# A change to a kernel

A Trainium2 kernel in raw Bass. Each change is traced through the code before it is run; then its result is given, and at the end why.

## The inputs

From the reference program:

~~~python
D_MODEL = 1024
BATCH = 1
SEQ = 512
DEPTH = 2
GRID_W = 64
CTX_LEN = 256
N_MIXERS = 4
EPS = 1e-6
ROPE_BASE = 10000.0
FOURIER_GROUPS = 8
DIFF_HEADS = 8
DIFF_HEAD_DIM = 64
DIFF_Q_BLOCK = 128
SSD_D_INNER = 2 * D_MODEL
SSD_HEAD_DIM = 64
SSD_HEADS = SSD_D_INNER // SSD_HEAD_DIM
SSD_STATE = 128
SSD_GROUPS = 8
SSD_CONV = 5
SSD_CONV_DIM = SSD_D_INNER + 2 * SSD_GROUPS * SSD_STATE
SSD_IN_DIM = SSD_D_INNER + SSD_CONV_DIM + 2 * SSD_HEADS
HGRN_HEAD_DIM = 128
HGRN_HEADS = D_MODEL // HGRN_HEAD_DIM
SCAN_CHUNK = 64
PEER_HEADS = 8
PEER_N_KEYS = 128
PEER_EXPERTS = PEER_N_KEYS ** 2
PEER_KEY_DIM = 256
PEER_TOPK = 16
PEER_BLOCK = 128
kernel_name = "hybrid_prefix_dit_fnet_diffattn_ssd_hgrn2_peer"
_drawn_inputs = setup_inputs
def setup_inputs(seed: int = 0) -> dict:
    key = jax.random.key(seed)
    ks = iter(jax.random.split(key, 40))
    D = D_MODEL
    def nrm(shape, scale):
        return jax.random.normal(next(ks), shape, jnp.float32) * scale
    def n_of(kind):
        return len(range(kind, DEPTH, N_MIXERS))
    nA, nB, nC, nD = n_of(0), n_of(1), n_of(2), n_of(3)
    dt0 = jnp.exp(jax.random.uniform(next(ks), (nC, 2, SSD_HEADS), jnp.float32,
                                     math.log(1e-3), math.log(1e-1)))
    return {
        "x": nrm((BATCH, SEQ, D), 1.0),
        "c": nrm((BATCH, D), 1.0),
        "ctx": nrm((BATCH, CTX_LEN, D), 1.0),
        "c_ctx": nrm((D,), 1.0),
        "w_mod": nrm((DEPTH, D, 6 * D), 0.5 * D ** -0.5),
        "b_mod": nrm((DEPTH, 6 * D), 0.02),
        "norm_g": 1.0 + nrm((DEPTH, 2, D), 0.02),
        "four_w_out": nrm((nA, D, D), D ** -0.5),
        "diff_w_in": nrm((nB, D, 3 * D), D ** -0.5),
        "diff_lam": nrm((nB, 4, DIFF_HEAD_DIM), 0.1),
        "diff_norm_g": 1.0 + nrm((nB, 2 * DIFF_HEAD_DIM), 0.02),
        "diff_w_out": nrm((nB, D, D), D ** -0.5),
        "ssd_w_in": nrm((nC, D, SSD_IN_DIM), D ** -0.5),
        "ssd_conv_w": nrm((nC, SSD_CONV, SSD_CONV_DIM), SSD_CONV ** -0.5),
        "ssd_conv_b": nrm((nC, SSD_CONV_DIM), 0.02),
        "ssd_a_log": jnp.log(jax.random.uniform(next(ks), (nC, 2, SSD_HEADS), jnp.float32, 1.0, 16.0)),
        "ssd_dt_bias": dt0 + jnp.log(-jnp.expm1(-dt0)),
        "ssd_d": 1.0 + nrm((nC, SSD_HEADS), 0.1),
        "ssd_norm_g": 1.0 + nrm((nC, SSD_D_INNER), 0.02),
        "ssd_w_out": nrm((nC, SSD_D_INNER, D), SSD_D_INNER ** -0.5),
        "hgrn_w_in": nrm((nD, D, 5 * D), D ** -0.5),
        "hgrn_lb": nrm((DEPTH, D), 0.1),
        "hgrn_norm_g": 1.0 + nrm((nD, D), 0.02),
        "hgrn_w_out": nrm((nD, D, D), D ** -0.5),
        "peer_wq": nrm((DEPTH, D, PEER_HEADS * PEER_KEY_DIM), D ** -0.5),
        "peer_keys": nrm((DEPTH, PEER_HEADS, 2, PEER_N_KEYS, PEER_KEY_DIM // 2), (PEER_KEY_DIM // 2) ** -0.5),
        "peer_u": nrm((DEPTH, PEER_EXPERTS, D), D ** -0.5),
        "peer_v": nrm((DEPTH, PEER_EXPERTS, D), 0.25),
        "final_g": 1.0 + nrm((D,), 0.02),
    }
def setup_inputs(seed=0):
    import zlib
    import numpy as np
    out = dict(_drawn_inputs(seed))
    spreads = {}
    factors = {'norm_g': 5.468, 'diff_lam': 2.69, 'diff_norm_g': 24.586, 'final_g': 7.412}
    for name, (base, spread) in spreads.items():
        noise = np.random.default_rng([zlib.crc32(name.encode()), seed]).standard_normal(out[name].shape)
        drawn = base * np.exp(spread * noise) if base else spread * noise
        out[name] = __import__('jax').numpy.asarray(drawn.astype(out[name].dtype))
    for name, factor in factors.items():
        out[name] = (out[name] * factor).astype(out[name].dtype)
    return out
~~~

## The kernel

This version passes the check below. Parts that the changes do not touch are left out, as marked.

~~~python
import math
import concourse.bass as bass
from concourse import mybir
P = 128
D = 1024
KD = D // P
SEQ, CTX = 512, 256
LT, CT = SEQ // P, CTX // P
NT = LT + CT
GRID_W = 64
GROUPS = 8
HEADS, HEAD_DIM = 8, 64
# ... lines 13 to 26 left out
EARLY = 4
LATE = 12 - EARLY
IN_STEPS = 5
LATE_SUMS = [1] * 11 + [0, 6, 4, 1, 1, 1]
X_AT = 0
# ... lines 32 to 38 stand in the diff
F_COLS_AT = 17024
F_Z_AT = 20200
F_Z2_AT = 26344
F_MINUS_AT = (27368, 27880)
# ... lines 43 to 52 stand in the diff
F_GA1_AT = 34536
F_WMOD_AT = 36584
F_LATE_PE_AT = (22248, 24296)
F_LOW_AT = (36584, 40680)
F_HIGH_AT = (38632, 42728)
F_SUM_AT = (44776, 36584)
F_YC_AT = 46824
# ... lines 60 to 66 stand in the diff
LATE_A1_AT = 7168
LATE_G1_AT = 9216
LATE_ONES1_AT = 16384
A_COLS_AT = 17536
# ... lines 71 to 90 left out
A_GA1_AT = 50920
# ... lines 92 to 103 left out
PIDENT_AT = 17664
# ... lines 105 to 111 left out
PERS_AT = 52968
ARENA = 56272
def build(nc, x, cc, w_mod0, w_early1, w_late1, b_mod, norm_g, cols, four_w, diff_w_in, diff_lam, diff_g, diff_w_out, peer_wq,
# ... lines 115 to 117 left out
    A = nc.alloc_sbuf_tensor("arena", [P, ARENA], F32)
    PS = nc.alloc_psum_tensor("ps", [P, 8 * 512], F32)
    def at(off, *shape):
        n = 1
        for s in shape:
            n *= s
        v = A[:, off:off + n]
        if len(shape) == 2:
            v = v.rearrange("p (a b) -> p a b", b=shape[1])
        if len(shape) == 3:
            v = v.rearrange("p (a b c) -> p a b c", b=shape[1], c=shape[2])
        return v
    def bank(b, n=512):
        return PS[:, b * 512:b * 512 + n]
    X = at(X_AT, NT, D)
    ident_sb = at(PIDENT_AT, P)
    pers = at(PERS_AT, 232)
    silu_c = pers[:, 0:16].rearrange("p (k s) -> p k s", s=2)
    c_in = pers[:, 16:32]
    ssq = pers[:, 32:40]
    rstd = pers[:, 40:48]
    lam = pers[:, 48:56]
    eps = pers[:, 56:57]
    neg_max = pers[:, 64:68]
# ... lines 142 to 148 stand in the diff
        if name not in sems:
            sems[name] = nc.alloc_semaphore(name)
        return sems[name]
    def wait(eng, name, value):
        if not (isinstance(value, int) and value <= 0):
            eng.wait_ge(sem(name), value)
    def mod_row(base, kind, stream):
        return at(base + kind * 2 * D + stream * D, D)
    def late_streams(i):
# ... lines 158 to 163 stand in the diff
        kind, half = ch // 2, ch % 2
        if kind == 2:
            return at((F_GA1_AT if i == 0 else A_GA1_AT) + s * D + half * 512, 512)
        return at(MOD2_AT + (kind % 3) * 2 * D + s * D + half * 512, 512)
    def late_bank(i, j, s):
        if i == 0:
            return bank((2 if j in (3, 5) else 4) + s)
        return bank(j % 2 if j < IN_STEPS - 1 else 7 if j < IN_STEPS else 4 if j == IN_STEPS else 1 if j < LATE - 1 else 5)
    def late_weights(i, q):
        if i == 0:
# ... lines 174 to 180 stand in the diff
                    16 * sum(1 for v in range(q + 1) if late_buffer(v) == late_buffer(q)))
# ... lines 182 to 191 stand in the diff
        return at(F_GAIN_AT if i == 0 else LATE_G1_AT, D)
    def late_tables(eng, i):
# ... lines 194 to 204 stand in the diff
            chunk = (w_mod0 if i == 0 else w_late1)[(EARLY if i == 0 else 0) + late_chunk(i, q)]
            wait(eng, n + "used", late_buffer_free(i, q))
            eng.dma_start(late_weights(i, q).rearrange("p k n -> p (k n)"),
                          chunk[:, q % 2 * 2048:q % 2 * 2048 + 2048]).then_inc(late_landed(i, q)[0], 16)
    def late_sum(dve, i, q):
        n = f"m{i}_late_"
# ... lines 211 to 217 stand in the diff
                a, c = late_acc(i, j, s), silu_c[:, k0 + k, s:s + 1]
                if k0 + k == 0:
                    last = nc.vector.tensor_scalar(a, w[:, k, :], c, None, ALU.mult)
                else:
                    last = nc.vector.scalar_tensor_tensor(out=a, in0=w[:, k, :], scalar=c, in1=a,
                                                          op0=ALU.mult, op1=ALU.add)
            if k < KD // 2 - 1:
# ... lines 225 to 231 stand in the diff
        return 8 * IN_STEPS * sum(done[:max(0, s - 1)]) // sum(done)
    def late_ready(j):
        return min(s for s in range(len(STEPS)) if late_share(s) >= 8 * (j + 1))
# ... lines 235 to 237 left out
    def late_one(dve, n):
        j, k, q = n // KD, n % KD, n // 4
        w, a, c = late_weights(1, q)[:, k % 4, :], late_acc(1, j, 0), silu_c[:, k, 0:1]
        if k % 4 == 0:
            dve.wait_ge(*late_landed(1, q))
        if k == 0:
            wait(dve, "m1_late_spread", j - 1)
            last = nc.vector.tensor_scalar(a, w, c, None, ALU.mult)
        else:
            last = nc.vector.scalar_tensor_tensor(out=a, in0=w, scalar=c, in1=a, op0=ALU.mult, op1=ALU.add)
        if k % 4 == 3:
            last.then_inc(sem("m1_late_used"), 1)
        last = dve.drain()
        if k == KD - 1:
            last.then_inc(sem("m1_late_sum"), 1)
# ... lines 253 to 277 stand in the diff
            for s in range(late_streams(i)):
                nc.vector.scalar_tensor_tensor(out=late_place(i, ch, s), in0=late_place(i, ch, s), scalar=1.0,
                                               in1=late_gain(i)[:, ch % 2 * 512:(ch % 2 + 1) * 512],
                                               op0=ALU.add, op1=ALU.mult)
# ... lines 282 to 285 left out
    f_ident = at(PIDENT_AT, P)
    f_z = [at(F_Z_AT + D * k, D) for k in range(6)] + [at(F_Z2_AT, D)]
    f_dftL = at(F_DFT_L_AT, 768)
    f_dftC = at(F_DFT_C_AT, 2, P)
    f_dftG = at(F_DFT_G_AT, 399)
# ... lines 291 to 297 stand in the diff
    f_spec = at(F_SPEC_AT, 4, 64)
# ... lines 299 to 310 stand in the diff
        n = 4 * P + SPECIAL[2]
        return at(F_AB_AT + 768 * (g % 2) + 64, n + 1)[:, 0:n + 1:n]
    def f_con(g):
        return bank(2, 256)
# ... lines 315 to 320 left out
    def f_even_ps(i):
        return bank((0, 6)[i % 2])
    def f_odd_ps(i):
        return bank((1, 7)[i % 2])
# ... lines 325 to 335 left out
    def f_gain(i):
        return at(F_GA1_AT + PAIRS[ITEMS[i][0]][0] // LT * D, D)[:, f_half(i)]
    xt = x.rearrange("(t p) d -> p t d", p=P)
    def fourier_sp(sp):
        def tiles_in(pair):
            sp.dma_start(X[:, 2 * pair:2 * pair + 2, :], xt[:, 2 * pair:2 * pair + 2, :]).then_inc(sem(f"x_in{pair}"), 16)
        def weights_in(ch):
            sp.dma_start(at(F_WMOD_AT + 4096 * ch, 4096), w_mod0[ch]).then_inc(sem(f"mod_w{ch}"), 16)
        sp.dma_start(c_in, cc).then_inc(sem("c_in"), 16)
        weights_in(0)
        tiles_in(0)
        tiles_in(1)
        weights_in(1)
# ... lines 349 to 357 stand in the diff
        late_load(sp, 0, 0, 3)
        for half in range(2):
            sp.wait_ge(sem("m0_product"), half + 1)
# ... lines 361 to 367 stand in the diff
        pool.wait_ge(sem("m0_product"), EARLY)
        pool.dma_start(f_w64, four_w64).then_inc(sem("w64_in"), 16)
        pool.wait_ge(sem("f_norm"), 2)
        for pair in range(3):
            pool.dma_start(X[:, 2 * pair:2 * pair + 2, :], xt[:, NT + 2 * pair:NT + 2 * pair + 2, :]
                           ).then_inc(sem("x_again"), 16)
        pool.wait_ge(sem("f_token"), GROUPS)
# ... lines 375 to 380 stand in the diff
        nc.gpsimd.memset(YS[:, :, 256 + SPECIAL[2]:256 + SPECIAL[2] + 1], 0.0).then_inc(sem("f_zero"), 1)
    def fourier_act(act):
        act.wait_ge(sem("c_in"), 16)
        nc.scalar.activation(silu_c.rearrange("p k s -> p (k s)"), c_in, ACT.Silu).then_inc(sem("silu"), 1)
        act.wait_ge(sem("eps"), 1)
        for lo, hi in ((0, LT), (LT, NT)):
            for t in range(lo, hi):
                act.wait_ge(sem(f"x_in{t // 2}"), 16)
                nc.scalar.activation(at(F_JUNK_AT, D), X[:, t, :], ACT.Square, accum_out=ssq[:, t:t + 1])
# ... lines 390 to 398 stand in the diff
            nc.scalar.copy(f_spec[:, q, :].rearrange("p (s n) -> p s n", n=32),
                           bank(3)[:, 3 * P:3 * P + 2].unsqueeze(2).to_broadcast([P, 2, 32]))
            last = nc.scalar.copy(YS[:, q, :], bank(6, 3 * P))
            if q == 3:
                nc.scalar.copy(f_c64, bank(7)[0:GROUPS, 0:3 * P])
                last = nc.scalar.copy(f_sp64.rearrange("p (s n) -> p s n", n=32),
                                      bank(7)[0:GROUPS, 3 * P:3 * P + 2].unsqueeze(2).to_broadcast([GROUPS, 2, 32]))
            last.then_inc(sem("f_chan_out"), 1)
        act.wait_ge(sem("f_coef"), 1)
        for g in range(GROUPS):
            act.wait_ge(sem("f_token"), g + 1)
            wait(act, "f_chan", g - 1)
            ab = f_ab(g)
            first = SPECIAL[2]
            nc.scalar.activation(ab[:, 0:4, :], bank(g % 2).rearrange("p (b n) -> p b n", n=P), ACT.Copy,
# ... lines 414 to 417 left out
            nc.scalar.activation(ab[:, 0, 0:1], bank(g % 2, 1), ACT.Identity, scale=f_scale[:, g, 0:1],
                                 bias=f_shift[:, g, 0:1])
            nc.scalar.activation(ab[:, 4, first:first + 1], f_con(g)[:, first:first + 1], ACT.Identity,
                                 scale=f_scale[:, g, 1:2], bias=f_shift[:, g, 1:2]).then_inc(sem("f_parts"), 1)
# ... lines 422 to 424 left out
    def item_out(act, i):
        act.wait_ge(sem("f_out"), i + 1)
        wait(act, "f_parted", i - 2 if i > MIRROR else 0)
        nc.scalar.copy(f_even(i), f_even_ps(i))
        nc.scalar.copy(f_odd(i), f_odd_ps(i)).then_inc(sem("f_evict"), 1)
    def mirror_out(act):
        act.wait_ge(sem("f_out"), MIRROR + 1)
        nc.scalar.copy(f_extra[:, 0:512], f_even_ps(MIRROR)[0:64, :])
# ... lines 433 to 446 stand in the diff
            dve.wait_ge(sem("f_rms"), 1 if lo == 0 else 2)
            nc.vector.reciprocal(rstd[:, lo:hi], rstd[:, lo:hi])
            dve.drain()
            half = (hi - lo) // 2
            for t in range(lo, lo + half):
                nc.vector.tensor_scalar(f_z[t], X[:, t, :], rstd[:, t:t + 1], None, ALU.mult)
            dve.drain()
            for t in range(lo + half, hi):
                nc.vector.scalar_tensor_tensor(out=f_z[t], in0=X[:, t, :], scalar=rstd[:, t:t + 1], in1=f_z[t - half],
                                               op0=ALU.mult, op1=ALU.subtract)
            dve.drain()
            for t in range(lo, lo + half):
                last = nc.vector.scalar_tensor_tensor(out=f_z[t], in0=X[:, t + half, :],
                                                      scalar=rstd[:, t + half:t + half + 1], in1=f_z[t],
                                                      op0=ALU.mult, op1=ALU.add)
            if lo == 0:
                dve.drain()
                nc.vector.tensor_tensor(f_z[6], f_z[0], f_z[1], ALU.subtract)
                dve.drain()
# ... lines 466 to 486 stand in the diff
                                    f_cols[:, GROUPS * c:GROUPS * (c + 1)].unsqueeze(2).to_broadcast([P, GROUPS, 2]),
                                    ALU.add)
        dve.drain()
        nc.vector.scalar_tensor_tensor(out=f_scale, in0=f_scale, scalar=1.0,
                                       in1=f_cols[:, 2 * GROUPS:3 * GROUPS].unsqueeze(2).to_broadcast([P, GROUPS, 2]),
                                       op0=ALU.add, op1=ALU.mult)
        for s, n in enumerate((SEQ, CTX)):
            nc.vector.tensor_scalar(f_shift[:, :, s], f_shift[:, :, s], float(math.sqrt(n / P)), None, ALU.mult)
        dve.drain().then_inc(sem("f_coef"), 1)
        late_sum(dve, 0, 1)
        late_sum(dve, 0, 2)
        late_sum(dve, 0, 3)
        for half in range(2):
            fourier_fold(dve, half)
        late_out(dve, 0, 0)
        for j in range(2, 4):
            late_sum(dve, 0, 2 * j)
# ... lines 504 to 510 stand in the diff
        late_out(dve, 0, 4)
        late_out(dve, 0, 5)
        dve.drain()
    def fourier_fold(dve, half):
        dve.wait_ge(sem(f"wout_in{half}"), 32)
        if half == 0:
            dve.wait_ge(sem("m0_product"), EARLY - 1)
        nc.vector.tensor_tensor(f_sum(half), f_low(half), f_high(half), ALU.add)
# ... lines 519 to 521 left out
    def fourier_first(dve, i):
# ... lines 523 to 525 left out
        nc.vector.tensor_tensor(f_plus, f_even(i), f_odd(i), ALU.add)
        nc.vector.tensor_tensor(f_minus(i), f_even(i), f_odd(i), ALU.subtract).then_inc(sem("f_parted"), 1)
        dve.drain()
        nc.vector.tensor_tensor(f_plus, f_plus, f_gain(i), ALU.mult)
        dve.drain()
        nc.vector.tensor_tensor(X[:, 0, f_half(i)], X[:, 0, f_half(i)], f_plus, ALU.add).then_inc(sem("f_first"), 1)
        dve.drain()
    def fourier_item(dve, i):
        pair = ITEMS[i][0]
        dve.wait_ge(sem("f_evict"), i + 1 if i > MIRROR else MIRROR + 1)
        both = [f_minus(i)]
        if i > MIRROR:
            nc.vector.tensor_tensor(f_plus, f_even(i), f_odd(i), ALU.add)
# ... lines 539 to 541 left out
            both = [f_plus, f_minus(i)]
# ... lines 543 to 546 left out
        for a in both:
            nc.vector.tensor_tensor(a, a, f_gain(i), ALU.mult)
        dve.drain()
        for t, a in zip(PAIRS[pair][2 - len(both):], both):
            nc.vector.tensor_tensor(X[:, t, f_half(i)], X[:, t, f_half(i)], a, ALU.add)
        last = dve.drain()
# ... lines 553 to 580 stand in the diff
                                             (2 * P, 2 * P, 2, 2 * P, True, False), (2 * P, 2 * P, 3, 4 * P, False, True)):
                nc.tensor.matmul(bank(g % 2)[:, o:o + n], f_z[z][:, g * P:(g + 1) * P], f_dftL[:, tab:tab + n],
                                 start=first, stop=end)
            if g >= 2:
# ... lines 585 to 587 left out
            wait(pe, "f_parts", g)
# ... lines 589 to 592 left out
        def channel_transform(g):
            pe.wait_ge(sem("f_parts"), g + 1)
            if g % 2 == 0:
                wait(pe, "f_chan_out", g // 2)
# ... lines 597 to 600 left out
            nc.tensor.matmul(bank(3, 3 * P).rearrange("p (b n) -> p b n", n=64), table, cos, start=not odd, stop=odd == 1)
            nc.tensor.matmul(bank(3)[:, 3 * P:3 * P + 2], table, alone, start=False, stop=odd == 1, skip_group_check=True)
            nc.tensor.matmul(bank(6, 3 * P).rearrange("p (b n) -> p b n", n=64), f_dftG[:, 192 + o:192 + o + P], sine,
                             start=not odd, stop=odd == 1)
            ends = f_dftG[:, 384 + 7 - g:384 + 15 - g]
            nc.tensor.matmul(bank(7)[0:GROUPS, 0:3 * P].rearrange("p (b n) -> p b n", n=64), ends, cos,
                             start=g == 0, stop=g == GROUPS - 1)
# ... lines 608 to 622 stand in the diff
            token_transform(g)
            if g in (4, 7):
                late_spread(pe, 0, (g - 4) // 3)
        for g in range(GROUPS - 2, GROUPS):
            channel_transform(g)
    def fourier_out(pe, i):
# ... lines 629 to 632 left out
        wait(pe, "f_evict", i - 1)
# ... lines 634 to 646 left out
    def late_product(pe):
        pe.wait_ge(sem("m0_late_pe"), 32)
        pe.wait_ge(sem("m0_late_read"), 3)
# ... lines 650 to 655 stand in the diff
        for q in range(4):
            nc.tensor.matmul(out_ps, rows[:, q, :], even[:, q, :], start=(q == 0), stop=False)
        return nc.tensor.matmul(out_ps, ends, f_w64[:, half * 512:half * 512 + 512], start=False, stop=True)
# ... lines 659 to 662 left out
    a_cols = at(A_COLS_AT, 3 * KD)
    a_scale = at(A_COLS_AT + 24, KD, 2)
    a_shift = at(A_COLS_AT + 40, KD, 2)
    a_cols_ps = bank(4, 32)
# ... lines 667 to 685 left out
    def a_tokens(t):
        return at(A_HT_AT[t] if t in FIRST else A_XN2_AT if t == FIFTH else A_HT2_AT, KD, P)
# ... lines 688 to 691 left out
    def beside_sp(sp):
        sp.dma_start(a_cols, cols[1]).then_inc(sem("a_tables_in"), 16)
        for c in range(PRODUCTS):
# ... lines 695 to 700 left out
            sp.dma_start(m_weights(c), w_early1[c]).then_inc(sem(f"mod_w{c}"), 16)
# ... lines 702 to 708 left out
    def mod_product(pe, c):
        pe.wait_ge(sem(f"mod_w{c}"), 32 if c < EARLY else 16)
        wait(pe, "m1_row", c - 1)
        w = m_weights(c).rearrange("p (k n) -> p k n", n=256)
        for k in range(KD):
            last = nc.tensor.matmul(bank(2 + 3 * (c % 2), 256)[0:2, :], silu_c[:, k, :], w[:, k, :],
                                    start=(k == 0), stop=(k == KD - 1))
        last.then_inc(sem("m1_product"), 1)
    def mod_columns(pe):
        pe.wait_ge(sem("m1_row"), PRODUCTS)
        pe.wait_ge(sem("e0_s_read"), NT * PEER_HEADS)
        for b in range(2 * KD):
# ... lines 721 to 723 left out
    def mod_row_out(act, c):
        act.wait_ge(sem("m1_product"), c + 1)
        nc.scalar.copy(a_row(c), bank(2 + 3 * (c % 2), 256)[0:2, :]).then_inc(sem("m1_row"), 1)
    def mod_coefficients(dve):
# ... lines 728 to 730 left out
        for c, dst in enumerate((a_shift, a_scale)):
            last = nc.vector.tensor_tensor(dst, sums[:, c, :, :],
                                           a_cols[:, KD * c:KD * (c + 1)].unsqueeze(2).to_broadcast([P, KD, 2]), ALU.add)
        last.then_inc(sem("m1_cols_read"), 1)
        dve.drain()
        nc.vector.scalar_tensor_tensor(out=a_scale, in0=a_scale, scalar=1.0,
                                       in1=a_cols[:, 2 * KD:3 * KD].unsqueeze(2).to_broadcast([P, KD, 2]),
                                       op0=ALU.add, op1=ALU.mult)
# ... lines 739 to 742 left out
    def token_roots(act, lo, hi):
        nc.scalar.activation(rstd[:, lo:hi], ssq[:, lo:hi], ACT.Sqrt, scale=1.0 / D, bias=eps
                             ).then_inc(sem("a_rms"), 1)
    def token_scale(dve, t, xn):
        nc.vector.tensor_scalar(xn, X[:, t, :], rstd[:, t:t + 1], None, ALU.mult).then_inc(sem("a_norm"), 1)
    def token_turn(pe, i, xn, ps):
        pe.wait_ge(sem("a_norm"), i + 1)
        for k in range(KD):
            last = nc.tensor.transpose(ps[:, k * P:(k + 1) * P], xn[:, k * P:(k + 1) * P], ident_sb)
        last.then_inc(sem("a_tr"), 1)
    def token_out(act, i, t, ps):
        act.wait_ge(sem("a_tr"), i + 1)
        s = t // LT
        for k in range(KD):
            last = nc.scalar.activation(a_tokens(t)[:, k, :], ps[:, k * P:(k + 1) * P], ACT.Identity,
                                        scale=a_scale[:, k, s:s + 1], bias=a_shift[:, k, s:s + 1])
        last.then_inc(sem("a_tr_out"), 1)
    def step_product(pe, i):
# ... lines 761 to 776 left out
        wait(pe, "p_read", i - 1)
        for k in range(KD):
            last = nc.tensor.matmul(bank(2 + i % 2, 256), a_tokens(t)[:, k, :], w[:, k, :],
                                    start=(k == 0), stop=(k == KD - 1))
        last.then_inc(sem("p_mm"), 1)
    def step_turn(pe, i):
        n = turned(i)
        pe.wait_ge(sem("p_rot"), n + 1)
        wait(pe, "p_turn_out", n - 1)
        for q in range(2):
            last = nc.tensor.transpose(bank(4 + n % 2)[:, q * P:(q + 1) * P],
                                       at(A_ROT_AT + 256 * (n % 2), 256)[:, q * P:(q + 1) * P], ident_sb)
        last.then_inc(sem("p_turn"), 1)
    def step_place(act, i):
# ... lines 791 to 794 left out
        nc.scalar.copy(dst[:, t, h0:h0 + 2, :], bank(4 + n % 2, 256).rearrange("p (q n) -> p q n", n=P)
                       ).then_inc(sem("p_turn_out"), 1)
    def step_rotate(dve, i):
        c, t = STEPS[i]
        dve.wait_ge(sem("p_mm"), i + 1)
        src = bank(2 + i % 2, 256)
# ... lines 801 to 804 left out
        wait(dve, "p_turn", n - 1)
# ... lines 806 to 810 left out
        cos = rope_sb[:, t, 0:1, :].to_broadcast([P, 4, 64])
        nc.vector.tensor_tensor(rot.rearrange("p (h d) -> p h d", d=64),
                                src.rearrange("p (h d) -> p h d", d=64), cos, ALU.mult)
# ... lines 814 to 817 left out
        for a in range(2):
            for b in range(2):
                sb_ = sin[:, a, b, :].unsqueeze(1).to_broadcast([P, 4, 16])
                last = nc.vector.tensor_tensor(t4[:, :, a, b, :], s4[:, :, a, 1 - b, :], sb_, ALU.mult)
        last.then_inc(sem("p_read"), 1)
        dve.drain()
        nc.vector.tensor_tensor(rot, rot, tmp, ALU.add).then_inc(sem("p_rot"), 1)
# ... lines 825 to 831 left out
    def beside_pe(pe, u, j):
# ... lines 833 to 836 left out
        if u == SIDE + 2 and j in (4, 7, 10, 13):
# ... lines 838 to 840 left out
            wait(pe, "a_tr_out", i)
# ... lines 842 to 874 left out
    def beside_dve(dve, u, b):
        if u == SIDE + 2 and b == 0:
            mod_coefficients(dve)
        if u == SIDE + 2 and b in (1, 2, 4, 5):
# ... lines 879 to 883 left out
            wait(dve, "a_tr", i)
# ... lines 885 to 902 left out
    turn_ps, o_ps = bank(6, HALF * P), bank(7, P)
# ... lines 904 to 933 left out
    def attention_sp(sp):
        sp.dma_start(lam_in, diff_lam.to_broadcast([P, 256])).then_inc(sem("lam_in"), 16)
# ... lines 936 to 947 left out
    def attention_pe(pe, first_tile_begin, first_tile_rest, second_query):
# ... lines 949 to 970 left out
        def scores(i):
            h, m = UNITS[i]
            place_free(pe, REAL[i] - 2)
            for c, lo, hi in ((0, 0, 4), (1, 0, 2), (1, 2, 6), (0, 4, 6)):
                if (c, lo) == (0, 4):
                    pe.wait_ge(sem("t_shared"), i + 1)
                last = nc.tensor.matmul(by_tile(score_ps(i)[:, c * K + lo * P:c * K + hi * P]),
                                        QT[64 * c:64 * c + 64, m, h, :], KT[64 * c:64 * c + 64, lo:hi, h, :],
                                        start=True, stop=True)
                if (c, lo) == (1, 0):
                    last.then_inc(sem("t_shared"), 1)
            last.then_inc(sem("t_scores"), 1)
        def turn(i, r):
            if r == 0:
                pe.wait_ge(sem("t_diff"), i + 1)
            wait(pe, "t_turn_out", 2 * i + r)
# ... lines 987 to 990 left out
        def mix(i):
            h = UNITS[i][0]
            pe.wait_ge(sem("t_turn_out"), 2 * (i + 1))
            wait(pe, "t_oT", i)
# ... lines 995 to 1025 left out
        late_spread(pe, 1, LATE - 2)
        late_spread(pe, 1, LATE - 1)
    def sum_ps(m):
        return bank((3, 1, 0, 0)[m])[:, HEADS * (m == 3):HEADS * (m == 3) + HEADS]
    def square_sums(pe, m):
# ... lines 1031 to 1033 left out
        for h in range(HEADS):
            last = nc.tensor.matmul(sum_ps(m)[:, h:h + 1], SQ(HEADS * m + h), late_ones(1)[:, 0:1],
                                    start=True, stop=True)
        last.then_inc(sem("t_sum"), 1)
    def root_spread(pe, m):
# ... lines 1039 to 1041 left out
        else:
            pe.wait_ge(sem("t_root"), 5)
            wait(pe, "t_onorm", 2 if m == 3 else 0)
        for h in range(HEADS):
            i = HEADS * m + h
            last = nc.tensor.matmul(spread_ps(m)[:, h * P:(h + 1) * P], roots[:, i:i + 1].to_broadcast([P, P]),
                                    ident_sb, start=True, stop=True)
        last.then_inc(sem("t_spread"), 1)
    def out_norm(dve, m):
        dve.wait_ge(sem("t_spread"), m + 1)
        nc.vector.scalar_tensor_tensor(out=QT[:, m, :, :], in0=QT[:, m, :, :], scalar=subg,
                                       in1=by_tile(spread_ps(m)), op0=ALU.mult, op1=ALU.mult
                                       ).then_inc(sem("t_onorm"), 1)
    def attention_out(pe, m, half):
        if (m, half) == (0, 0):
            pe.wait_ge(sem("wo_in"), 80)
        if (m, half) == (1, 0):
            pe.wait_ge(sem("m1_late_read"), LATE)
# ... lines 1060 to 1069 left out
    def attention_act(act, first_tile, second_copy):
# ... lines 1071 to 1077 left out
        def exponentials(i):
            act.wait_ge(sem("t_max"), i + 1)
            wait(act, "t_diff", i - 1)
            for c in range(2):
                last = nc.scalar.activation(prob(i)[:, c, :], score_ps(i)[:, c * K:(c + 1) * K], ACT.Exp,
                                            scale=scale,
                                            bias=neg_max[:, 2 * (i % 2) + c:2 * (i % 2) + c + 1],
                                            accum_out=total_of(i, c))
            act.drain().then_inc(sem("t_exp"), 1)
        def values_out(i):
            act.wait_ge(sem("t_mix"), i + 1)
            if i % HEADS == 0:
                wait(act, "t_sum", i // HEADS - 1)
            nc.scalar.activation(SQ(i), o_ps, ACT.Square).then_inc(sem("t_sq"), 1)
            nc.scalar.copy(OT(i), o_ps).then_inc(sem("t_oT"), 1)
# ... lines 1093 to 1096 left out
        for p in range(PLACES):
            if p + 1 in REAL:
                exponentials(REAL.index(p + 1))
            if p in REAL:
                i = REAL.index(p)
                wait(act, "t_mix", i - 1)
                for r in range(2):
                    act.wait_ge(sem("t_turn"), 2 * i + r + 1)
                    nc.scalar.copy(probT(i)[:, HALF * r:HALF * (r + 1), :],
# ... lines 1106 to 1114 left out
    def lambda_sums(dve):
        dve.wait_ge(sem("lam_in"), 32)
        for j in range(2):
            nc.vector.tensor_tensor_reduce(out=at(A_TMP_AT, 64), in0=lam_in[:, 128 * j:128 * j + 64],
                                           in1=lam_in[:, 128 * j + 64:128 * j + 128], scale=1.0, scalar=0.0,
                                           op0=ALU.mult, op1=ALU.add, accum_out=lam[:, j:j + 1])
            dve.drain()
        nc.vector.tensor_scalar(subg, subg, 1.0 - LAM_INIT, None, ALU.mult).then_inc(sem("t_lam_sum"), 1)
    def lambda_full(dve):
# ... lines 1124 to 1126 left out
        nc.vector.tensor_scalar(lam[:, 5:6], lam[:, 4:5], -LAM_INIT, None, ALU.add)
        dve.drain()
    def attention_dve(dve, first_tile, second_keys):
        nc.vector.memset(late_ones(1), 1.0)
# ... lines 1131 to 1144 left out
        def maxima(i):
# ... lines 1146 to 1149 left out
            nc.vector.tensor_scalar(nm, nm, -scale, None, ALU.mult).then_inc(sem("t_max"), 1)
        def difference(i):
            pr, r = prob(i), rz_at[:, i % 2:i % 2 + 1]
            dve.wait_ge(sem("t_exp"), i + 1)
            wait(dve, "t_turn", 2 * (i - 1))
            nc.vector.reciprocal(r, total_of(i, 1))
            dve.drain()
            nc.vector.scalar_tensor_tensor(out=r, in0=r, scalar=lam[:, 5:6], in1=total_of(i, 0),
                                           op0=ALU.mult, op1=ALU.mult)
            dve.drain()
            nc.vector.scalar_tensor_tensor(out=pr[:, 2, :], in0=pr[:, 1, :], scalar=r, in1=pr[:, 0, :],
                                           op0=ALU.mult, op1=ALU.add).then_inc(sem("t_diff"), 1)
# ... lines 1162 to 1175 left out
        late_out(dve, 1, LATE - 2)
        late_out(dve, 1, LATE - 1)
        nc.vector.tensor_copy(at(A_GAIN1_AT, D), at(A_GA1_AT, D))
# ... lines 1179 to 1185 left out
    def square_roots(dve, first, end):
        mine = slice(HEADS * first, HEADS * end)
        sums = bank((3, 1, 0)[first], HEADS * (end - first))
        nc.vector.scalar_tensor_tensor(out=root_eps[:, mine], in0=first_totals[:, mine], scalar=EPS,
                                       in1=first_totals[:, mine], op0=ALU.mult, op1=ALU.mult)
        dve.wait_ge(sem("t_sum"), end)
        dve.drain()
        nc.vector.scalar_tensor_tensor(out=roots[:, mine], in0=sums, scalar=1.0 / P,
                                       in1=root_eps[:, mine], op0=ALU.mult, op1=ALU.add).then_inc(sem("t_root"), 1)
    def attention_finish(dve, m):
        tmp = at(A_YTMP_AT, D)
        dve.wait_ge(sem("t_y"), m + 1)
        nc.vector.tensor_tensor(tmp, out_ps(m), at(A_GAIN1_AT if m else A_GA1_AT, D), ALU.mult
                                ).then_inc(sem("t_y_out"), 1)
        dve.drain()
        nc.vector.tensor_tensor(X[:, m, :], X[:, m, :], tmp, ALU.add).then_inc(sem("t_done"), 1)
        dve.drain()
    def peer(layer, order):
# ... lines 1204 to 1209 left out
        def W(eng, name, value):
            if name in BOTH and value > 0:
                wait(eng, "e_" + name, layer * BOTH[name] + value)
            elif name not in BOTH:
                wait(eng, n_ + name, value)
# ... lines 1215 to 1218 left out
        hT = at(PHT_AT, KD, P)
# ... lines 1220 to 1228 left out
        wq = [at(place, KD, 256) for place in WQ_PLACES[layer]]
# ... lines 1230 to 1251 left out
        q_ps, qT_ps = bank(2, 256), bank(2)[:, 256:512]
# ... lines 1253 to 1258 left out
        def s_ps(r):
            return bank(0 if layer and r == 0 else 4 if paired(r) and r % 2 else 3, 256)
# ... lines 1261 to 1278 left out
        def add_row(dve, n):
# ... lines 1280 to 1282 left out
            if ADDED[n] == ADDED[n // TOPK // PEER_HEADS * PEER_HEADS * TOPK]:
                last = nc.vector.tensor_scalar(a, row, act_out[:, j:j + 1], None, ALU.mult)
            else:
                last = nc.vector.scalar_tensor_tensor(out=a, in0=row, scalar=act_out[:, j:j + 1], in1=a,
                                                      op0=ALU.mult, op1=ALU.add)
# ... lines 1288 to 1294 left out
        def mod_of(t, kind):
            return mod_row(MOD2_AT, kind, order[t] // LT)
        def q_product(pe, r):
# ... lines 1298 to 1301 left out
            w = at(A_WQ0_AT[r], KD, 256) if alone(r) else wq[head]
            for k in range(KD):
                last = nc.tensor.matmul(q_ps, hT[:, k, :], w[:, k, :],
                                        start=(k == 0), stop=(k == KD - 1))
# ... lines 1306 to 1322 left out
        def copy_q(act, r):
            W(act, "q", r + 1)
            W(act, "qT", r)
            nc.scalar.copy(q_sb, q_ps).then_inc(S("q_out"), 1)
        def copy_qT(act, r):
            W(act, "qT", r + 1)
            W(act, "scores", r)
            nc.scalar.copy(at(QT1_AT, 256), qT_ps).then_inc(S("qT_out"), 1)
# ... lines 1331 to 1352 left out
        def first_pairs(dve, r):
            dve.drain()
            nc.vector.tensor_tensor(cand.rearrange("p (a b) -> p a b", b=TOPK),
                                    top[:, 0:16].unsqueeze(2).to_broadcast([P, TOPK, TOPK]),
# ... lines 1357 to 1380 left out
        def expert_numbers(dve, r):
# ... lines 1382 to 1393 left out
            nc.vector.scalar_tensor_tensor(out=idx_sb[:, r % AHEAD_UNITS, :], in0=part[:, 0:16], scalar=float(N_KEYS),
                                           in1=part[:, 16:32], op0=ALU.mult, op1=ALU.add).then_inc(S("idx"), 1)
        def gates(dve, r):
# ... lines 1397 to 1399 left out
            nc.vector.tensor_scalar(gate_sb[:, r % AHEAD_UNITS, :], expo, rtotal, None, ALU.mult).then_inc(S("gates"), 1)
            dve.drain()
        def norm_act(act, t):
# ... lines 1403 to 1407 left out
            if t == 1 and layer == 0:
                act.wait_ge(sem("m0_late_spread"), LATE)
# ... lines 1410 to 1413 left out
            nc.scalar.activation(r1, s1, ACT.Sqrt, scale=1.0 / D, bias=eps).then_inc(S("rms"), 1)
        def norm_dve(dve, t):
# ... lines 1416 to 1421 left out
            nc.vector.tensor_tensor(h_of(t), h_of(t), mod_of(t, 0), ALU.add).then_inc(S("h"), 1)
# ... lines 1423 to 1430 left out
        def copy_h(act, t):
            W(act, "hT", t + 1)
            nc.scalar.copy(at(PHT_AT, D), hT_ps(t)).then_inc(S("hT_out"), 1)
# ... lines 1434 to 1503 left out
        def finish_tile(dve, t):
            W(dve, "acc", t + 1)
            if ADDED[(t + 1) * PEER_HEADS * TOPK] > ADDED[t * PEER_HEADS * TOPK]:
                nc.vector.tensor_tensor(sum_of(t), sum_of(t), acc(t), ALU.add).then_inc(S("acc_free"), 1)
                dve.drain()
                nc.vector.tensor_tensor(h_of(t), sum_of(t), mod_of(t, 2), ALU.mult)
            else:
                nc.vector.tensor_tensor(h_of(t), acc(t), mod_of(t, 2), ALU.mult).then_inc(S("acc_free"), 1)
            dve.drain()
            nc.vector.tensor_tensor(X[:, order[t], :], X[:, order[t], :], h_of(t), ALU.add).then_inc(S("x_out"), 1)
# ... lines 1514 to 1522 left out
        def last_dve(dve, t):
# ... lines 1524 to 1528 left out
            nc.vector.scalar_tensor_tensor(out=y_of(t), in0=X[:, t, :], scalar=rstd[:, t:t + 1], in1=at(LAST_G_AT, D),
                                           op0=ALU.mult, op1=ALU.mult).then_inc(sem("l_done"), 1)
# ... lines 1531 to 1719 left out
        def load_wq(eng, h):
            eng.dma_start(at(WQ_PLACES[layer][h], 2048), peer_wq[layer, h]).then_inc(sem(f"wq{h}"), 16)
        def gathers(pool):
            for n in range(slots):
# ... lines 1724 to 1740 left out
                if layer == 0 and n < len(F_OUT_READY):
                    wait(pool, "f_out", F_OUT_READY[n])
# ... lines 1743 to 1747 left out
        def first_layer():
            with nc.Block() as block:
                @block.sync
                def _(sp):
                    fourier_sp(sp)
                    sp.wait_ge(sem("m0_late_row"), 1)
# ... lines 1754 to 1761 left out
                    sp.wait_ge(sem("m0_late_spread"), LATE)
# ... lines 1763 to 1769 left out
                def _(pool):
# ... lines 1771 to 1773 left out
                    pool.wait_ge(sem("m0_late_used"), 2 * (LATE - 3) - 1)
                    pool.dma_start(keys, keys_t[0]).then_inc(S("keys"), 16)
                    pool.wait_ge(sem("m0_late_row"), 1)
# ... lines 1777 to 1838 left out
        def second_layer():
            with nc.Block() as block:
                @block.sync
                def _(sp):
# ... lines 1843 to 1851 left out
                    sp.dma_start(at(LAST_G_AT, D), final_g.to_broadcast([P, D])).then_inc(sem("final_g_in"), 16)
# ... lines 1853 to 1857 left out
                def _(pool):
# ... lines 1859 to 1864 left out
                    pool.wait_ge(sem("m1_late_used"), 2 * LATE - 1)
# ... lines 1866 to 1869 left out
                def _(pe):
# ... lines 1871 to 1876 left out
                    pe.wait_ge(sem("m1_late_read"), LATE)
# ... lines 1878 to 1900 left out
def kernel(**inputs):
# ... lines 1902 to 1979 left out
    place = np.argsort(order)
    return r.results[0]["out"][place].reshape(1, SEQ, D)
~~~

## The check

Each version is built for the chip and then run in the instruction-level simulator with its race detector on. The run must end, and the outputs must be finite and agree with the reference within bounds. A version can fail by a data race, a semaphore race, a deadlock, NaN or inf, wrong values, a read of memory that it has not written, or a refusal by the build. The simulator fills memory that was never written with NaN and refuses most reads of bytes that still belong to an earlier tile. The race detector takes semaphore waits and drains, with what follows from them, as order. Queue order serves between TensorE's matmuls and transposes, except in the row-tile case below; on another engine it does not order a compute instruction's write after an earlier compute instruction's read, whatever the distance. It also counts as data races, when nothing orders them, two engines on one PSUM bank and 32-partition quadrant, reads included; two matmuls from different row tiles of one tiling mode into one bank and quadrant; and two Pool instructions in which different Q7 cores both read or both write the same 16 partitions, the cores being counted from each operand's start partition. A wait on an engine's compute instruction covers its earlier compute instructions. Most reads of SBUF or PSUM bytes last written under another tensor's name are refused, padding included.

## Change 1, to the kernel above

~~~diff
--- before.py
+++ after.py
@@ -32,7 +32,6 @@
 MOD2_AT = 6144
 H_AT = 18432
 F_GAIN_AT = 12288
-F_ROW_AT = 13312
 F_AB_AT = 54736
 F_EXTRA_AT = 26344
 F_JUNK_AT = 15360
@@ -43,10 +42,10 @@
 F_DFT_L_AT = 27368
 F_DFT_C_AT = 28136
 F_DFT_G_AT = 28392
-F_LATE_ROW_AT = 28392
+F_LATE_ROW_AT = (28392, 15360)
 F_PLUS_AT = 28904
 F_SP64_AT = 29416
-F_LATE_W_AT = (29672, 31720, 18152, 34536)
+F_LATE_W_AT = (29672, 31720, 18152, 34536, 50920)
 F_ONES_AT = 33768
 F_C64_AT = 33896
 F_SPEC_AT = 34280
@@ -60,7 +59,6 @@
 F_YS_AT = 48360
 F_W64_AT = 49896
 F_LATE_ACC_AT = (53200, 13312, 26344)
-F_PART_AT = 54224
 F_EVEN_AT = (54224, 54736)
 F_ODD_AT = (55248, 55760)
 LATE_W1_AT = (44776, 46824, 12288, 14336)
@@ -142,7 +140,6 @@
     zsum = pers[:, 72:76]
     rz_at = pers[:, 80:84]
     norms = pers[:, 112:208]
-    pick = pers[:, 96:100]
     subg = pers[:, 100:101]
     sems = {}
     def sem(name):
@@ -158,6 +155,7 @@
         return 2 if i == 0 else 1
     PE_CHUNK = 4
     SUMMED = [j for j in range(LATE) if j != PE_CHUNK]
+    PE_HALF, HALVED = 9, 5
     def late_chunk(i, q):
         return SUMMED[q // 2] if i == 0 else q // 2
     def late_place(i, ch, s):
@@ -174,7 +172,7 @@
             return at(F_LATE_W_AT[late_buffer(q)], KD // 2, 512)
         return at(LATE_W1_AT[q % 4 if q < 2 * (IN_STEPS + 1) else q % 2], KD // 2, 512)
     def late_buffer(q):
-        return q % 3 if q < 2 * (LATE - 3) else q % 2 if q < 2 * (LATE - 2) else 3
+        return 4 if q == PE_HALF else q % 3 if q < 2 * (LATE - 3) else q % 2 if q < 2 * (LATE - 2) else 3
     def late_landed(i, q):
         if i == 0:
             return (sem(f"m0_late_w{late_buffer(q)}"),
@@ -182,10 +180,10 @@
         return sem(f"m{i}_late_w{q % 4}"), 16 * (q // 4 + 1)
     def late_buffer_free(i, q):
         if i == 0:
-            return max([v + 1 for v in range(q) if late_buffer(v) == late_buffer(q)], default=0)
+            return max([v + 1 - (v > PE_HALF) for v in range(q) if late_buffer(v) == late_buffer(q)], default=0)
         return q - 1 if q >= 2 * (IN_STEPS + 2) else q - 3
     def late_acc(i, j, s):
-        return at((F_LATE_ACC_AT[2 if j == 5 else j % 2] if i == 0 else LATE_A1_AT + 512 * (j % 2)) + 512 * s, 512)
+        return at((F_LATE_ACC_AT[2 if j == HALVED else j % 2] if i == 0 else LATE_A1_AT + 512 * (j % 2)) + 512 * s, 512)
     def late_ones(i):
         return at(F_ONES_AT if i == 0 else LATE_ONES1_AT, P)
     def late_gain(i):
@@ -194,11 +192,9 @@
         n = f"m{i}_late_"
         eng.dma_start(late_gain(i), norm_g[i:i + 1, 1, :].to_broadcast([P, D])).then_inc(sem(n + "bias"), 16)
         for kind in range(2, 6):
-            for s in range(late_streams(i)):
-                place = (at((F_GA1_AT if i == 0 else A_GA1_AT) + s * D, D) if kind == 2
-                         else mod_row(MOD2_AT, kind % 3, s))
-                eng.dma_start(place, b_mod[i:i + 1, kind * D:(kind + 1) * D].to_broadcast([P, D])
-                              ).then_inc(sem(n + "bias"), 16)
+            place = at(F_GA1_AT if i == 0 else A_GA1_AT, D) if kind == 2 else mod_row(MOD2_AT, kind % 3, 0)
+            eng.dma_start(place, b_mod[i:i + 1, kind * D:(kind + 1) * D].to_broadcast([P, D])
+                          ).then_inc(sem(n + "bias"), 16)
     def late_load(eng, i, first=0, end=2 * LATE):
         n = f"m{i}_late_"
         for q in range(first, end):
@@ -211,7 +207,7 @@
         j, k0 = late_chunk(i, q), q % 2 * (KD // 2)
         w = late_weights(i, q)
         dve.wait_ge(*late_landed(i, q))
-        if q % 2 == 0 and (i or j != 5):
+        if q % 2 == 0 and (i or j != HALVED):
             wait(dve, n + "spread", j - 1)
         for k in range(KD // 2):
             for s in range(late_streams(i)):
@@ -225,7 +221,7 @@
                 dve.drain()
         last.then_inc(sem(n + "used"), 1)
         last = dve.drain()
-        if q % 2:
+        if q % 2 or i == 0 and j == HALVED:
             last.then_inc(sem(n + "sum"), 1)
     def late_share(s):
         done = [1] * (len(STEPS) - N_FIRST - 2)
@@ -253,25 +249,29 @@
     def late_spread(pe, i, j):
         n = f"m{i}_late_"
         if i == 0 and j == PE_CHUNK:
-            pe.wait_ge(sem("m0_late_row"), 1)
+            pe.wait_ge(sem("m0_late_row"), 2)
         else:
             pe.wait_ge(sem(n + "sum"), j + (0 if i == 0 and j > PE_CHUNK else 1))
         wait(pe, n + "read", j if i else (0, 1, 2, 0, 3, 4, 5, 7)[j])
         for s in range(late_streams(i)):
             if i == 0 and j == PE_CHUNK:
-                last = nc.tensor.matmul(late_bank(i, j, s), f_ident[0:2, s:s + 1].to_broadcast([2, P]), f_late_row,
+                last = nc.tensor.matmul(late_bank(i, j, s), f_ident[0:2, s:s + 1].to_broadcast([2, P]), f_late_row(0),
                                         start=True, stop=True)
             else:
-                last = nc.tensor.matmul(late_bank(i, j, s), late_ones(i), late_acc(i, j, s), start=True, stop=True)
+                both = i == 0 and j == HALVED
+                last = nc.tensor.matmul(late_bank(i, j, s), late_ones(i), late_acc(i, j, s), start=True, stop=not both)
+                if both:
+                    last = nc.tensor.matmul(late_bank(i, j, s), f_ident[0:2, s:s + 1].to_broadcast([2, P]), f_late_row(1),
+                                            start=False, stop=True)
         last.then_inc(sem(n + "spread"), 1)
     def late_out(dve, i, j):
         n = f"m{i}_late_"
         ch = EARLY + j
         if j == 0:
-            dve.wait_ge(sem(n + "bias"), 16 * (1 + 4 * late_streams(i)))
+            dve.wait_ge(sem(n + "bias"), 16 * 5)
         dve.wait_ge(sem(n + "spread"), j + 1)
-        for s in range(late_streams(i)):
-            last = nc.vector.tensor_tensor(late_place(i, ch, s), late_place(i, ch, s), late_bank(i, j, s), ALU.add)
+        for s in reversed(range(late_streams(i))):
+            last = nc.vector.tensor_tensor(late_place(i, ch, s), late_place(i, ch, 0), late_bank(i, j, s), ALU.add)
         last.then_inc(sem(n + "read"), 1)
         if ch // 2 == 4:
             dve.drain()
@@ -291,7 +291,6 @@
     PAIRS = ((0, 3), (1, 2), (4, 5))
     MIRROR = 2
     ITEMS = [(0, 0), (0, 1), None, (1, 0), (2, 0), (1, 1), (2, 1)]
-    f_late_row = at(F_LATE_ROW_AT, 512)[0:2, :]
     SPECIAL = {0: 0, 2: 32}
     YC, YS = at(F_YC_AT, 4, 3 * P), at(F_YS_AT, 4, 3 * P)
     f_c64, f_sp64 = at(F_C64_AT, 3 * P)[0:GROUPS, :], at(F_SP64_AT, 64)[0:GROUPS, :]
@@ -299,12 +298,10 @@
     f_w64 = at(F_W64_AT, D)[0:GROUPS, :]
     f_extra = at(F_EXTRA_AT, D)[0:64, :]
     f_cols_ps = bank(3, 32)
+    def f_late_row(r):
+        return at(F_LATE_ROW_AT[r], 512)[0:2, :]
     def f_weights(ch):
         return at(F_WMOD_AT + 4096 * ch, KD, 512)
-    def f_row(ch):
-        return at(F_ROW_AT + 512 * ch, 512)[0:2, :]
-    def f_part(s):
-        return at(F_PART_AT + 512 * s, 512)
     def f_ab(g):
         return at(F_AB_AT + 768 * (g % 2), 6, P)
     def f_alone(g):
@@ -349,9 +346,9 @@
         sp.dma_start(f_ident, ident).then_inc(sem("e0_tables"), 16)
         sp.dma_start(at(SMALL_AT + 340, TOPK), iota).then_inc(sem("e0_tables"), 16)
         sp.dma_start(f_cols, cols[0]).then_inc(sem("f_cols_in"), 16)
+        tiles_in(2)
         weights_in(2)
         weights_in(3)
-        tiles_in(2)
         sp.dma_start(at(F_DFT_L_AT, 768), dft_l).then_inc(sem("dft_in"), 16)
         sp.dma_start(at(F_DFT_C_AT, 256), dft_c).then_inc(sem("dft_in"), 16)
         sp.dma_start(at(F_DFT_G_AT, 399), dft_g).then_inc(sem("dft_in"), 16)
@@ -361,7 +358,7 @@
             for part, place in enumerate((f_low(half), f_high(half))):
                 o = 4096 * half + 2048 * part
                 sp.dma_start(place, four_w[:, o:o + 2048]).then_inc(sem(f"wout_in{half}"), 16)
-        late_load(sp, 0, 3, 2 * (LATE - 3))
+        late_load(sp, 0, 3, PE_HALF)
     def fourier_pool(pool):
         pool.wait_ge(sem("m0_late_used"), 1)
         late_tables(pool, 0)
@@ -375,6 +372,7 @@
         for half in range(2):
             pool.dma_start(at(F_LATE_PE_AT[half], 2048), w_mod0[EARLY + PE_CHUNK][:, 2048 * half:2048 * half + 2048]
                            ).then_inc(sem("m0_late_pe"), 16)
+        late_load(pool, 0, PE_HALF, PE_HALF + 1)
     def fourier_no_sine(pool):
         pool.wait_ge(sem("f_chan_out"), 4)
         nc.gpsimd.memset(YS[:, :, 0:1], 0.0)
@@ -390,9 +388,6 @@
                 nc.scalar.drain()
             nc.scalar.activation(rstd[:, lo:hi], ssq[:, lo:hi], ACT.Sqrt, scale=1.0 / D, bias=eps
                                  ).then_inc(sem("f_rms"), 1)
-            for ch in range(EARLY // 2) if lo == 0 else range(EARLY // 2, EARLY):
-                act.wait_ge(sem("m0_product"), ch + 1)
-                nc.scalar.copy(f_row(ch), bank(6 + ch % 2)[0:2, :]).then_inc(sem("m0_row"), 1)
         def chan_out(q):
             act.wait_ge(sem("f_chan"), 2 * q + 2)
             nc.scalar.copy(YC[:, q, :], bank(3, 3 * P))
@@ -433,14 +428,12 @@
         nc.scalar.copy(f_extra[:, 512:D], f_odd_ps(MIRROR)[0:64, :]).then_inc(sem("f_evict"), 1)
     def late_row_out(act):
         act.wait_ge(sem("m0_late_product"), 1)
-        nc.scalar.copy(f_late_row, bank(4)[0:2, :]).then_inc(sem("m0_late_row"), 1)
+        nc.scalar.copy(f_late_row(0), bank(4)[0:2, :]).then_inc(sem("m0_late_row"), 1)
+        act.wait_ge(sem("m0_late_product"), 2)
+        nc.scalar.copy(f_late_row(1), bank(5)[0:2, :]).then_inc(sem("m0_late_row"), 1)
     def fourier_dve(dve):
         nc.vector.memset(eps, EPS).then_inc(sem("eps"), 1)
         nc.vector.memset(late_ones(0), 1.0)
-        nc.vector.memset(pick, 0.0)
-        dve.drain()
-        nc.vector.memset(pick[:, 0:1], 1.0)
-        nc.vector.memset(pick[:, 3:4], 1.0)
         def norm(lo, hi):
             for t in range(lo, hi, 2):
                 dve.wait_ge(sem(f"x_in{t // 2}"), 16)
@@ -466,21 +459,10 @@
                 last = nc.vector.tensor_tensor(f_z[0], f_z[0], f_z[1], ALU.add)
             last.then_inc(sem("f_norm"), 1)
         norm(0, LT)
-        dve.wait_ge(sem(f"mod_w{EARLY - 1}"), 16)
-        for k in range(KD // 2, KD):
-            for s in range(2):
-                a, w, c = f_part(s), f_weights(EARLY - 1)[:, k, :], silu_c[:, k, s:s + 1]
-                if k == KD // 2:
-                    last = nc.vector.tensor_scalar(a, w, c, None, ALU.mult)
-                else:
-                    last = nc.vector.scalar_tensor_tensor(out=a, in0=w, scalar=c, in1=a, op0=ALU.mult, op1=ALU.add)
-            if k < KD - 1:
-                dve.drain()
-        last.then_inc(sem("m0_part"), 1)
         norm(LT, NT)
         late_sum(dve, 0, 0)
         dve.wait_ge(sem("f_cols_in"), 16)
-        dve.wait_ge(sem("m0_cols"), 1)
+        dve.wait_ge(sem("m0_product"), EARLY)
         sums = f_cols_ps.rearrange("p (c g s) -> p c g s", c=2, s=2)
         for c, dst in enumerate((f_shift, f_scale)):
             nc.vector.tensor_tensor(dst, sums[:, c, :, :],
@@ -504,7 +486,6 @@
             late_sum(dve, 0, 2 * j + 1)
             late_out(dve, 0, j - 1)
         late_sum(dve, 0, 8)
-        late_sum(dve, 0, 9)
         for i in range(2):
             fourier_first(dve, i)
         late_out(dve, 0, 3)
@@ -553,28 +534,14 @@
         if i > MIRROR:
             last.then_inc(sem("f_parted"), 1)
     def fourier_pe(pe):
-        def product(ch):
+        def columns(ch):
             pe.wait_ge(sem(f"mod_w{ch}"), 16)
-            wait(pe, "m0_row", ch - 1)
-            end = KD // 2 if ch == EARLY - 1 else KD
-            for k in range(end):
-                last = nc.tensor.matmul(bank(6 + ch % 2)[0:2, :], silu_c[:, k, :], f_weights(ch)[:, k, :],
-                                        start=(k == 0), stop=(k == end - 1))
-            last.then_inc(sem("m0_product"), 1)
-        def columns(ch):
-            pe.wait_ge(sem("m0_row"), ch + 1)
             for b in range(4):
                 o = 2 * (4 * ch + b)
-                last = nc.tensor.matmul(f_cols_ps[:, o:o + 2], f_row(ch)[:, b * P:(b + 1) * P], f_ident[0:2, 0:2],
-                                        start=True, stop=(ch < EARLY - 1))
-                if ch == EARLY - 1:
-                    if b == 0:
-                        pe.wait_ge(sem("m0_part"), 1)
-                    for s in range(2):
-                        last = nc.tensor.matmul(f_cols_ps[:, o:o + 2], f_part(s)[:, b * P:(b + 1) * P],
-                                                pick[:, 2 * s:2 * s + 2], start=False, stop=(s == 1))
-            if ch == EARLY - 1:
-                last.then_inc(sem("m0_cols"), 1)
+                for k in range(KD):
+                    last = nc.tensor.matmul(f_cols_ps[:, o:o + 2], f_weights(ch)[:, k, b * P:(b + 1) * P],
+                                            silu_c[:, k, :], start=(k == 0), stop=(k == KD - 1))
+            last.then_inc(sem("m0_product"), 1)
         def token_transform(g):
             wait(pe, "f_parts", g - 1)
             for o, n, z, tab, first, end in ((0, P, 0, 0, True, True), (P, P, 6, P, True, True),
@@ -608,15 +575,9 @@
             nc.tensor.matmul(bank(7)[0:GROUPS, 3 * P:3 * P + 2], ends, alone, start=False, stop=g == GROUPS - 1,
                              skip_group_check=True).then_inc(sem("f_chan"), 1)
         pe.wait_ge(sem("silu"), 1)
-        product(0)
-        product(1)
+        for ch in range(EARLY):
+            columns(ch)
         pe.wait_ge(sem("e0_tables"), 32)
-        columns(0)
-        product(2)
-        columns(1)
-        product(3)
-        columns(2)
-        columns(3)
         pe.wait_ge(sem("dft_in"), 48)
         pe.wait_ge(sem("f_norm"), 1)
         for g in range(GROUPS):
@@ -650,6 +611,11 @@
         for k in range(KD):
             w = at(F_LATE_PE_AT[k // 4], KD // 2, 512)
             last = nc.tensor.matmul(bank(4)[0:2, :], silu_c[:, k, :], w[:, k % 4, :], start=(k == 0), stop=(k == KD - 1))
+        last.then_inc(sem("m0_late_product"), 1)
+        pe.wait_ge(*late_landed(0, PE_HALF))
+        for k in range(KD // 2, KD):
+            last = nc.tensor.matmul(bank(5)[0:2, :], silu_c[:, k, :], late_weights(0, PE_HALF)[:, k % 4, :],
+                                    start=(k == KD // 2), stop=(k == KD - 1))
         last.then_inc(sem("m0_late_product"), 1)
     def even_product(pe, out_ps, rows, ends, half):
         even = f_sum(half).rearrange("p (q n) -> p q n", n=512)
~~~

### Trace

1. Hunks in order.
 - F_ROW, F_PART and `pick` are removed.
 - F_LATE_ROW_AT gains a second place, 15360. F_LATE_W_AT gains a fifth buffer, 50920.
 - PE_HALF = 9 and HALVED = 5 are added.
 - `late_buffer(9)` is 4, and `late_buffer_free` skips q = 9.
 - `late_tables` loads the bias into the stream 0 place only.
 - `late_sum` also signals "sum" at q = 8.
 - `late_spread` waits m0_late_row 2 for chunk 4, and adds a second matmul for chunk 5 (banks 2, 3).
 - `late_out` waits 16 * 5, runs s reversed, and takes `late_place(i, ch, 0)` as in0.
 - `f_late_row` becomes a function, and `f_row` and `f_part` go.
 - SP moves `tiles_in(2)` and stops late loads at q = 8. Pool loads q = 9.
 - Act loses the f_row copies and gains a copy of bank 5.
 - DVE loses the partial product and `late_sum(9)`, and waits m0_product 4 instead of m0_cols.
 - PE computes columns directly into bank 3, and `late_product` adds a half product in bank 5.

2. Direct columns. `columns(ch)` waits `mod_w{ch}` 16 and the earlier `silu`. For ch 0, b 0, it writes o = 0..1 with eight matmuls of K = 128, M = 128, N = 2; the last trip has o = 30. Does each `start=(k == 0)` in bank 3 spoil the other sums? The Trainium skill's PSUM page states that the first matmul of a group clears written bits over the bank, not data. Each group of eight is finished before the next starts, so the finished columns keep their values. DVE reads after `dve.wait_ge(sem("m0_product"), EARLY)`, that is 4, once per chunk.

3. Removed waits. m0_row, m0_part and m0_cols lose both increments and printed waits. PE no longer needs `f_ident` for the columns, and `e0_tables` 32 is still waited before the later uses. SP's `m0_product` waits of 1 and 2 still mean that chunks 0 and 1 (36584..44776) have been read. `fourier_fold` waits 3 before writing 44776, in chunk 2, whose readers have then finished. `silu_c` on DVE: the `f_rms` wait follows Silu on Act and covers it.

4. Late buffers. q = 0..8 use 0,1,2,0,1,2,0,1,2; q = 9 uses 4; q = 10, 11 use 0, 1; q = 12, 13 use 3. `m0_late_used` is 9 after q = 8 and receives nothing for q = 9. For q = 10 the earlier users are 0, 3, 6, giving 7. For q = 11 it is 8. For q = 13, v = 12 gives 13 - 1 = 12, which matches nine sums plus q = 10, 11, 12. The printed pool wait of `2 * (LATE - 3) - 1` = 9 is still met by q = 8. The sums and waits for q = 10 onward are in left-out lines.

5. Does buffer 4 (50920..52968) collide? It is the tail of mod chunk 3 (48872..52968). Pool waited `m0_product` EARLY much earlier in its queue, so that chunk has been consumed. `f_w64` ends at 50920 and `pers` starts at 52968. The landing semaphore is m0_late_w4 at 16, and PE waits `late_landed(0, PE_HALF)`. Left-out layer 0 peer places might use this range; the printed lines do not decide that.

6. Half product. Chunk 5 is `SUMMED[4]`, q = 8 holds k 0..3 and q = 9 holds k 4..7; the PE loop `range(KD // 2, KD)` with `w[:, k % 4]` agrees. Bank 5 was last read by `late_out` 2, covered by `m0_late_read` 3. Act copies bank 5 and makes m0_late_row 2, which spread 4 waits before writing banks 4 and 5. Is the row ready for chunk 5? Spread 4 precedes it if PE follows the semaphore numbering, and its wait for 2 covers it. Sum count for j = 5: chunks 0..3 give 4 and q = 8 gives 5; the wait asks for 5.

7. Chunk 5 accumulation: `late_ones` by acc with stop False, then the two-row matmul with start False, same bank and columns. Both operands start at partition 0, so both start in the first row tile. The value is the column sum plus row s, which is right. Row 1 lives at 15360, earlier the Act junk of `F_JUNK_AT`; Act's own `f_rms` signal leads through DVE and PE to `m0_late_product`, so the overwrite is ordered.

8. Bias count. One gain and four kinds (2..5) make 5 DMAs, 80 in all, for either layer; `16 * 5` agrees. Stream 1 places are no longer loaded, so are they written before a read? `late_out` writes them first as outputs, so no unwritten read follows.

9. The new `late_out` loop for i = 0, j = 0: ch = 4, kind 2, half 0. `late_place(0, 4, 0)` is 34536..35048 and `late_place(0, 4, 1)` is 35560..36072.
 - Trip one, s = 1: DVE reads 34536..35048 and bank 5, writes 35560.
 - Trip two, s = 0: DVE reads 34536..35048 and bank 4, and writes 34536..35048.

 The second instruction overwrites bytes that the first reads. The reversed order makes the values right if execution is serial, so is the order enforced?

10. Between the two there is no `dve.drain()` and no wait; the loop body is the single line `last = nc.vector.tensor_tensor(late_place(i, ch, s), late_place(i, ch, 0), late_bank(i, j, s), ALU.add)`. Under the check, queue order outside TensorE does not put a write after an earlier read. The drain for `ch // 2 == 4` comes after both trips. The increment on "read" is also after both. By contrast `norm` has `tensor_tensor(f_z[6], f_z[0], f_z[1], ...)`, then `dve.drain()`, before `f_z[0]` is rewritten. In the former loop each stream touched its own place, so no such pair existed.

11. Does any other line close it? An in-place read of one instruction is harmless, but the stream 1 read belongs to a different instruction. The banks 4 and 5 are distinct and do not add a dependency. The same pair recurs for every j in layer 0: for ch = 6, kind 3, it reads and rewrites 6144..6656. Layer 1 has one stream and is clean.

12. Deadlock check for the remaining waits: Pool's q = 9 load has free value 0, so `wait` emits nothing. PE's new wait depends on that DMA, and Act's second copy on PE. No printed edge goes back from those to Pool. The increments reach both thresholds.

13. Weighing: the unordered write after read at 34536 in the first `late_out(dve, 0, 0)` exists on every schedule and is met before the left-out peer phase matters. The possible overlaps of 50920 and 15360 are only unseen risks and would mostly be races too. The forecast is that the race detector reports a data race between the two VectorE adds of `late_out`.

Verdict before the run: it fails with a data race (chance of passing: 7 in 100).

### Result

The version passed the check. It also gave the right result on a Trainium2 chip.

## Why change 1 passed

A near version failed with a data race:

~~~text
RaceCondition: Single-core race (core 0)
WRITE(arena) without proper synchronization with prior op WRITE(arena) which is Activation instruction #61, but this WRITE is only synchronized with Activation instructions through #59.
Prior Instruction I-7704 : ACT TensorCopy wait:S[m0_late_product]>=2 out=[dt.float32@arena_set+14336:[[56272, 2], [1, 512]]] in=[dt.float32@ps_set+2560:[[4096, 2], [1, 512]]]  update:S[m0_late_row]++1
Current Instruction I-7706 : ACT Activation wait:S[f_first]>=2 out=[dt.float32@arena_set+14336:[[56272, 128], [1, 1024]], dt.float32@arena_set+18149:[[56272, 128], [1, 1]]] in=[dt.float32@arena_set:[[56272, 128], [1, 1024]], 0, 1, 0] func=ActivationFunctionType.Square 
~~~

From that version to this one:

~~~diff
--- before.py
+++ after.py
@@ -43,5 +43,5 @@
 F_DFT_C_AT = 28136
 F_DFT_G_AT = 28392
-F_LATE_ROW_AT = (28392, 14336)
+F_LATE_ROW_AT = (28392, 15360)
 F_PLUS_AT = 28904
 F_SP64_AT = 29416
~~~

The second row is the tight placement. `late_row_out` now ends by copying `bank(5)[0:2, :]` into `f_late_row(1)`, 512 words on two partitions. In the near version that row starts at 14336. The message shows a later Act Square writing 1024 words from 14336, so it covers the row. Its wait, `f_first>=2`, orders it only after Activation instruction #59, while the copy is #61. The message applies the rule: order on the Act queue alone does not order the two writes. `F_LATE_ROW_AT = (28392, 15360)` puts the row at 15360..15872, and the Square's output ends at 15360, so they no longer meet. The earlier Act user of 15360, `F_JUNK_AT`, is ordered before the copy through `f_rms`, `f_norm`, Pool's load of q = 9 and the second `m0_late_product`.

`late_out` reads the stream 0 place for stream 1, then updates it in place. `reversed` keeps the bias intact for stream 1. The run reported no race there. Likely the second add's own read of exactly those bytes matters to the detector, but neither a message nor the Trainium skill says so. On the chip, the skill describes VectorE as strict FIFO, with a next operation that is not held able to start early; the result there was right. No run of a version with the streams in forward order and `late_place(i, ch, 0)` read for both is shown.

The trace in hindsight. Steps 11 and 13 went wrong. The facts in steps 9 and 10 are true: the second add overwrites bytes that the first reads, and no `dve.drain()` stands between them. Step 11 then dismissed the second add's own read of those bytes, and step 13 took the pair from `late_place(i, ch, 0)` for a race on every schedule. The stated check rule does support that suspicion, and the passing run refutes the forecast. The trace assumed that the rule reaches an instruction that itself reads the bytes it overwrites; no printed line settles that, so a lower confidence was due. The contrast with `norm` proved nothing, since a drain there does not show that one is required here.

Step 7 examined 15360 only against the earlier `F_JUNK_AT` writer. It did not ask what Act writes near the row afterwards, which is where the near version failed, and step 13 set that place aside as an unseen risk. The buffer, bank and semaphore counts in steps 4, 6 and 8 hold on recount: 9, 7, 8 and 12 for `m0_late_used`, 5 for the sum, and 80 for the bias.

To carry over. When a change gives a ScalarE result a new scratch place, compare its full range with that engine's later writes as well as its earlier ones, because queue order alone did not order the two writes here. Do not call an undrained read followed by an in-place update of the same VectorE bytes a certain checker race.
